# A change to a kernel

A Trainium2 kernel in raw Bass. Each change is traced through the code before it is run; then its result is given, and at the end why.

## The inputs

From the reference program:

~~~python
D_MODEL = 1024
BATCH = 1
SEQ = 256
DEPTH = 2
CHUNK = 64
HEAD_DIM = 64
ROT_DIM = HEAD_DIM // 4
ROPE_THETA = 500000.0
N_HEADS_A = 6
N_HEADS_B = 5
N_HEADS_C = 5
WIDTH_A = N_HEADS_A * HEAD_DIM
WIDTH_B = N_HEADS_B * HEAD_DIM
WIDTH_C = N_HEADS_C * HEAD_DIM
MIX_WIDTH = WIDTH_A + WIDTH_B + WIDTH_C
IDX_HEADS = 8
IDX_DIM = 64
TOPK_MAX = 256
PREV_CHUNKS = 8
BAND = (PREV_CHUNKS + 1) * CHUNK
REL_CLIP = 128
Q_BLOCK = 128
N_BRANCH = 3
FFN_HIDDEN = -(-8 * D_MODEL // (3 * 256)) * 256
RMS_EPS = 1e-6
FORGET_BIAS_LO = 2.0
FORGET_BIAS_HI = 6.0
SPLIT_SIZES = (WIDTH_A, WIDTH_A, WIDTH_A, IDX_HEADS * IDX_DIM, IDX_DIM, IDX_HEADS,
               3 * WIDTH_B, 3 * WIDTH_C, N_HEADS_C, N_BRANCH * D_MODEL)
IN_WIDTH = sum(SPLIT_SIZES)
N_MIXERS = 2
MOBA_HEADS = 16
MOBA_BLOCK = 256
MOBA_TOPK = 3
MOBA_Q_CHUNK = 32
DIL_GROUPS = ((128, 1), (512, 4), (2048, 16))
DIL_HEADS_PER_GROUP = 4
DIL_HEADS = DIL_HEADS_PER_GROUP * len(DIL_GROUPS)
DIL_BLOCK = 128
def setup_inputs(seed=0):
    out = dict(first_inputs(seed))
    for name, value in second_inputs(seed + 1).items():
        if name != "x":
            out[name + "_2"] = value
    return out
def setup_inputs(seed=0):
    import zlib
    import numpy as np
    out = dict(_drawn_inputs(seed))
    spreads = {}
    factors = {'ada_b': 3.32, 'norm1_g': 3.155}
    for name, (base, spread) in spreads.items():
        noise = np.random.default_rng([zlib.crc32(name.encode()), seed]).standard_normal(out[name].shape)
        drawn = base * np.exp(spread * noise) if base else spread * noise
        out[name] = __import__('jax').numpy.asarray(drawn.astype(out[name].dtype))
    for name, factor in factors.items():
        out[name] = (out[name] * factor).astype(out[name].dtype)
    return out
~~~

## The kernel

This version passes the check below. Parts that the changes do not touch are left out, as marked.

~~~python
from contextlib import ExitStack
import numpy as np
import concourse.bass as bass
from concourse import mybir
F32 = mybir.dt.float32
F32R = mybir.dt.float32r
I32 = mybir.dt.int32
ALU = mybir.AluOpType
ACT = mybir.ActivationFunctionType
AX_X = mybir.AxisListType.X
P = 128
S = 256
NT = S // P
D = 1024
KT = D // P
CW = 512
DEPTH = 2
DH = 64
# ... lines 19 to 27 left out
RMS_EPS, LN_EPS = 1e-6, 1e-5
# ... lines 29 to 43 left out
IN_W = GATE + 3 * D
N_PROJ = -(-PROJ_W // CW)
N_GATE = 3 * D // CW
PROJ_SRC = (0, QB, QB + 5 * DH, QB + 10 * DH, QB + 15 * DH, QB + 20 * DH, QB + 25 * DH, FC, PROJ_W)
PROJ_DST = (0, QB, KB, VB, QC, KC, VC, FC)
def proj_pieces(j):
    out = []
    for a, b, d in zip(PROJ_SRC, PROJ_SRC[1:], PROJ_DST):
# ... lines 52 to 57 left out
        else:
            out.append([lo - j * CW, d, hi - lo])
# ... lines 60 to 63 left out
FIRST_BANK = {(0, 2): 0, (0, 0): 1, (0, 3): 0, (0, 1): 1}
ADA_HOME = (("gates",) * 8 + ("mod",) * 2 + ("masks",) * 2, ("masks",) * 6 + ("gates",) * 4 + ("masks",) * 2)
NH = 5
NV = 5
UNIT_K = 2
SPLIT = 4
BRANCHES = ((0, "C"), (1, "C"), (0, "B"), (0, "A"), (1, "B"), (1, "A"))
BRANCH_K = {"A": (0, (0, 1, 2)), "B": (3, (0, 1, 2)), "C": (5, (3, 4, 5))}
BRANCH_TURNS = {21: 0, 23: 1, 24: 2, 25: 3}
def constants():
# ... lines 74 to 80 stand in the diff
    parts += [("causal", np.where(d >= 0, 0.0, NEG))]
    parts += [("band", np.where(k // CHUNK <= (P + p) // CHUNK, 0.0, NEG))]
    parts.append(("tri", np.where(P + p <= np.arange(3 * P)[None, :], 1 / SCALE, 0.0)))
    inv2 = (1.0 / (np.float32(10000.0) ** (np.arange(0, DH, 2, dtype=np.float32) / np.float32(DH)))).astype(np.float32)
    for t in range(NT):
        ang = ((t * P + p).astype(np.float32) * inv2[None]).astype(np.float32).astype(np.float64)
        parts.append((f"cc{t}", np.concatenate([np.cos(ang), np.cos(ang)], 1)))
        parts.append((f"ss{t}", np.concatenate([-np.sin(ang), np.sin(ang)], 1)))
    for g, (window, dil) in enumerate(DIL):
        parts.append((f"dil{g}", np.where((d >= 0) & (d <= window) & (d % dil == 0), 0.0, NEG)))
    at, cols = {}, 0
    for name, a in parts:
        at[name] = (cols, cols + a.shape[1])
        cols += a.shape[1]
    return np.concatenate([a for _, a in parts], 1).astype(np.float32), at
class Signal:
    def __init__(self, sem, name, book):
        self.sem, self.name, self.known, self.new = sem, name, book[0], book[1]
        self.count = 0
    def mark(self, event):
        self.count += 1
        self.new[self.name, event] = self.count
        return 1
    def at(self, event):
        return self.known[self.name, event] if self.known else 1
def plan():
    chunks, stream = [], []
    count = {"w": 0, "ada": 0, "vec": 0}
    pair = [0]
    def chunk(key, src, row0, ktiles, col0, ncols, steps=None):
        c = dict(key=key, kind="gemm", pair=pair[0] % 2, ncols=ncols, units=[])
        pair[0] += 1
        for k0 in range(0, ktiles, UNIT_K):
            n = min(UNIT_K, ktiles - k0)
            u = dict(kind="w", index=count["w"], n=n, ncols=ncols, src=(src, row0 + k0 * P, n, col0, ncols))
            u["tiles"] = [[(k0 + i, i)] for i in range(n)] if steps is None else steps[k0 // UNIT_K]
            count["w"] += 1
            c["units"].append(u)
        chunks.append(c)
# ... lines 120 to 124 left out
    def ada(l, c):
        units = []
        for i in range(KT // UNIT_K):
            units.append(dict(kind="ada", index=count["ada"], l=l, c=c, i=i))
            count["ada"] += 1
        return dict(key=("ada", l, c), kind="ada", units=units, bank=FIRST_BANK.get((l, c), c % 2))
    def norm1_g(l, half):
        return vec(("norm1_g", l, half), ("norm1_g", l), half * CW)
    def ada_vecs(l, c):
        vs = [vec(("ada_b", l, c), ("ada_b", l), c * CW)]
        if c in (2, 3):
            vs.append(norm1_g(l, c - 2))
        if c in (8, 9):
            vs.append(vec(("norm2_g", l, c - 8), ("norm2_g", l), (c - 8) * CW))
        return vs
    def put(c, vec_args=None):
        stream.extend(c["units"][:-1])
        if vec_args:
            stream.append(vec(*vec_args))
        stream.append(c["units"][-1])
    def phase(parts, adas, summed=True, lead=0, tail=0):
        units = [(l, c, n) for l, c in adas for n in range(KT // UNIT_K)]
        made = {}
        total = sum(-(-args[3] // UNIT_K) for _, args in parts) - lead - tail
        seen = sent = 0
        for vec_args, args in parts:
# ... lines 151 to 174 left out
    for l in range(DEPTH):
        parts = []
# ... lines 177 to 189 left out
        parts = []
# ... lines 191 to 203 left out
        parts = []
# ... lines 205 to 213 left out
        for cc in range(1 if l + 1 < DEPTH else 0, D // CW):
            put(chunk(("ffo", l, cc), ("w_ffn_out", l), 0, FFN // P, cc * CW, CW))
    stream.extend(vec(("final_g", h), ("final_g",), h * CW) for h in range(2))
    for i in range(2):
        heads = (MOBA_H, DIL_H)[i]
        w = 3 * heads * DH
        for j in range(-(-w // CW)):
            n = min(CW, w - j * CW)
            put(chunk(("qkv", i, j), (("moba_w_qkv", "dil_w_qkv")[i],), 0, KT, j * CW, n))
# ... lines 223 to 225 left out
        for j in range(DFF // CW):
            put(chunk(("mi", i, j), ("mlp_w_in", i), 0, KT, j * CW, CW))
# ... lines 228 to 232 left out
    for kind in ("ada", "w"):
# ... lines 234 to 236 left out
    for c in chunks:
        place = c["pair"] if c["kind"] == "gemm" else ("ada", c["bank"])
        c["before"] = last.get(place)
        last[place] = c["key"]
# ... lines 241 to 254 left out
def program(nc, ctx, dram, out, cat, book):
# ... lines 256 to 263 left out
    ada_ring = [i for i in ring if i["kind"] == "ada"]
    first_homes = ("rows",) * NPR + ("gates",) * NG + ("upper",) * NU
    def home_of(u):
        n = ada_ring.index(u)
        return first_homes[n] if n < len(first_homes) else ADA_HOME[u["l"]][u["c"]]
    for home, size in (("gates", NG), ("masks", NC), ("mod", 1), ("rows", NPR), ("upper", NU)):
# ... lines 270 to 277 left out
    def place(name, shape, dt=F32, at=None):
        size = int(np.prod(shape[1:])) * 4
        offset = plan_at[0] if at is None else at
        if at is None:
            plan_at[0] += -(-size // 32) * 32
        top.append(offset + size)
        t = nc.alloc_sbuf_tensor_at(name, list(shape), dt, offset=offset)
# ... lines 285 to 291 stand in the diff
    VEC, _ = place("row_vectors", [P, NV, CW])
    PROJ, union = place("proj_rows", [P, NT, PROJ_W])
    GATES, gates_at = place("gate_rows", [P, NT, 3 * D])
    ADA_G, _ = place("ada_units", [P, NG, UNIT_K, CW], at=gates_at)
    ADA_P, _ = place("ada_units_3", [P, NPR, UNIT_K, CW], at=union)
    assert NPR * UNIT_K * CW <= NT * PROJ_W
    AT, _ = place("turned_wide", [P, DFF // P, 2, S], F32R, at=union)
    TG, _ = place("ffn_tanh", [P, 2, NT, CW], at=union + FFN // P * 2 * S * 4)
# ... lines 300 to 305 stand in the diff
    def in_mod(name, shape):
        t, at = place(name, shape, at=free_at[0])
        free_at[0] = at + -(-int(np.prod(shape[1:])) * 4 // 32) * 32
        assert free_at[0] <= mod_at + 2 * D * 4
        return t
    QKT = in_mod("qk_turned", [P, 2, 2 * S])
    KIT = in_mod("idx_keys_turned", [P, S])
    IDX = in_mod("idx_scores", [P, 3 * P])
    KEY2 = IDX[:, 0:NT * P].rearrange("p (t n) -> p t n", t=NT)
    QKV, _ = place("qkv_rows", [P, NT, 3 * D], at=union)
    RTMP, _ = place("rotary_tmp", [P, 2, CW], at=union + DFF // P * 2 * S * 4)
    QKV_END = union + NT * 3 * D * 4
    QKT2, _ = place("qk_turned_2", [P, 3, 2 * S], at=QKV_END)
    PT2, _ = place("probs_turned_2", [P, 3, 3 * P], at=QKV_END + 3 * 2 * S * 4)
    plan_at[0] = -(-max(top) // 64) * 64
    SM, _ = place("scores", [P, 3, 3 * P])
    PT, pt_at = place("probs_turned", [P, 2, 3 * P])
    MB, mb_at = place("bias_masks", [P, HB, S])
    CM, cm_at = place("forget_masks", [P, HC, 3 * P])
    BT, _ = place("branch_turned", [P, 6, 2, S], F32R, at=mb_at)
    assert mb_at + 6 * 2 * S * 4 <= cm_at + HC * 3 * P * 4
    ADA_M, _ = place("ada_units_2", [P, NC, UNIT_K, CW], at=pt_at)
    assert pt_at + NC * UNIT_K * CW * 4 <= cm_at + HC * 3 * P * 4
    n_early, n_const = cat["inv"][1], cat["dil0"][0]
    CON, _ = place("constants", [P, n_const])
    DILM, _ = place("dilated_masks", [P, 3, S], at=cm_at)
    SMALL, _ = place("small", [P, 420])
    SQ = SM[:, :, :].rearrange("p a b -> p (a b)")[:, 0:NT * CW].rearrange("p (t n) -> p t n", t=NT)
    POS, _ = place("positions_int", [P, NT], I32)
    RB, _ = place("rel_rows", [DEPTH * HB, 2 * REL + 1], at=cm_at)
    RE, _ = place("rel_extended", [DEPTH * HB, 3 * P], at=cm_at + 2048)
    assert max(top) <= nc.sbuf_usable_end, (max(top), nc.sbuf_usable_end)
    scratch = nc.dram_tensor("rel_scratch", [DEPTH * HB, 3 * P], F32)
    def con(name):
        a, b = cat[name]
        return CON[:, a:b]
# ... lines 342 to 346 left out
    COND, CT = small(KT), small(KT)
# ... lines 348 to 352 left out
    SHIFT = ZN[:, 0:KT]
    MV, RSTD, NMR = small(4), small(2), small(2)
    BANK = [ctx.enter_context(nc.psum_tensor(f"bank{i}", [P, CW], F32)) for i in range(8)]
    SB_ = (4, 5)
    TQ, TP = 6, 7
    ONE = dict(score=1, turn=3, weigh=3, qk=QKT, pt=PT, n_pt=2, n_qk=2, sb=(SB_,), tp=(TP,), act_copies=False)
    TWO = dict(score=3, turn=5, weigh=7, qk=QKT2, pt=PT2, n_pt=3, n_qk=3, sb=(SB_, (0, 2)), tp=(TP, 3, 1), act_copies=True)
# ... lines 360 to 369 left out
    ada_in = {"gates": [sem(f"ada_in{i}") for i in range(NG)], "masks": [sem(f"ada_in_2_{i}") for i in range(NC)],
              "rows": [sem(f"ada_in_3_{i}") for i in range(NPR)], "upper": [sem(f"ada_in_4_{i}") for i in range(NU)],
              "mod": [sem("ada_in_5")]}
    vec_in = [sem(f"vec_in{i}") for i in range(NV)]
    x_in, c_in, pos_in, const_in, rel_in = (sem(n) for n in ("x_in", "c_in", "pos_in", "const_in", "rel_in"))
# ... lines 375 to 383 left out
    product = signal("product")
    drained = signal("drained")
    turned = signal("turned")
    turned_hi = signal("turned_hi")
    turned_lo = signal("turned_lo")
    rows = signal("rows")
# ... lines 390 to 406 left out
    def tile_rows(src):
        name, *ix = src
        a = dram[name]
        return a[ix[0]] if ix else (a[0] if len(a.shape) == 3 else a)
    def raw_ready(e, u):
        e.wait_ge(raw_in[u["slot"]], 16 * (u["turn"] + 1))
    def ada_raw(u):
# ... lines 414 to 419 stand in the diff
        v = vec_of[name]
        e.wait_ge(vec_in[v["index"] % NV], 16 * (v["index"] // NV + 1))
        return VEC[:, v["index"] % NV, 0:v["ncols"]]
    vectors = [i for i in stream if i["kind"] == "vec"]
    last_unit = {c["key"]: c["units"][-1]["index"] for c in chunks if c["kind"] == "gemm"}
    def freed_by(vec):
        what, *ix = vec["name"]
        if what == "norm1_g" and ix[0] == 0:
            return gained, ix[1]
        if what in ("norm1_g", "norm2_g"):
            return drained, ("ada", ix[0], ix[1] + (2 if what == "norm1_g" else 8))
        if what in ("ada_b", "b_in", "b_gate"):
            return drained, ({"ada_b": "ada", "b_in": "proj", "b_gate": "gate"}[what], *ix)
# ... lines 433 to 435 left out
    def _(sp):
        sp.dma_start(COND, dram["c"].rearrange("b (p k) -> (b p) k", p=P)).then_inc(c_in, 16)
        sp.dma_start(CON[:, 0:n_early], dram["constants"][:, 0:n_early]).then_inc(const_in, 16)
        for item in stream:
# ... lines 440 to 454 left out
            if item["kind"] == "ada":
# ... lines 456 to 464 left out
                src = dram["ada_w"][l].rearrange("(p k) n -> p k n", p=P)[:, i * UNIT_K:(i + 1) * UNIT_K, c * CW:(c + 1) * CW]
# ... lines 466 to 475 left out
        for t in range(NT):
            if t == 0:
                sp.wait_ge(rows.sem, rows.at(("h", ("end2", 1), 0, 1)))
# ... lines 479 to 483 left out
    def _(pool):
        def gain_rows(half):
            pool.wait_ge(x_in, 16)
            g = vec_ready(pool, ("norm1_g", 0, half))
            cols = slice(half * CW, (half + 1) * CW)
            for t in range(NT):
                ins = pool.tensor_tensor(O[:, t, cols], X[:, t, cols], g, ALU.mult)
# ... lines 491 to 493 left out
        def modulation_sum(u):
            pool.wait_ge(ada_in["mod"][0], 16 * (u["turn"] + 1))
            total = MOD[:, u["c"] * CW:(u["c"] + 1) * CW]
            for k in range(UNIT_K):
                kt = u["i"] * UNIT_K + k
                part = ada_raw(u)[:, k, :]
                ins = pool.tensor_scalar(part if kt else total, part, COND[:, kt:kt + 1], None, ALU.mult)
                if kt:
                    ins.then_inc(pool_chain.sem, pool_chain.mark(("scaled", u["c"], kt)))
                    pool.wait_ge(pool_chain.sem, pool_chain.at(("scaled", u["c"], kt)))
                    ins = pool.tensor_tensor(total, total, part, ALU.add)
                if k < UNIT_K - 1:
                    ins.then_inc(pool_chain.sem, pool_chain.mark(("added", u["c"], kt)))
                    pool.wait_ge(pool_chain.sem, pool_chain.at(("added", u["c"], kt)))
            ins.then_inc(ada_pooled.sem, ada_pooled.mark(u["index"]))
            pool.wait_ge(ada_pooled.sem, ada_pooled.at(u["index"]))
        pool.memset(FIRST[32:64, CW:2 * CW], 0.0).then_inc(cleared.sem, cleared.mark("shift"))
        pool.memset(FIRST[32:64, 2 * CW:4 * CW], 1.0 / 32).then_inc(cleared.sem, cleared.mark("ones"))
        pool.wait_ge(cleared.sem, cleared.at("ones"))
        gain_rows(0)
        pool.wait_ge(rows.sem, rows.at("cond"))
        for u in (i for i in ring if i["kind"] == "w"):
# ... lines 516 to 519 left out
            for b in range(n):
                pool.tensor_tensor(LO[:, s, b, 0:w], RAW[:, u["slot"], b, 0:w], HI_[:, s, b, 0:w].bitcast(F32),
                                   ALU.subtract).then_inc(lo_ready.sem, lo_ready.mark((u["index"], b)))
# ... lines 523 to 525 left out
    def _(pe):
# ... lines 527 to 535 left out
                pe.wait_ge(drained.sem, drained.at(c["before"]))
        def unit(c, i, A, tiles=range(NT), between=None):
            u = c["units"][i]
            if i == 0 and tiles[0] == 0 and c["before"] is not None:
# ... lines 540 to 556 left out
            elif i == len(c["units"]) - 1:
                ins.then_inc(product.sem, product.mark(("first tile", c["key"])))
# ... lines 559 to 569 left out
        def turn_tile(tag, src, n, ready):
# ... lines 571 to 575 left out
            for j in range(4):
                ins = pe.transpose(BANK[(TQ, TP)[n % 2]][:, j * P:(j + 1) * P],
                                   src[:, t, (4 * half + j) * P:(4 * half + j + 1) * P], con("ident"))
            ins.then_inc(turned.sem, turned.mark((tag, "tile", n)))
# ... lines 580 to 586 left out
                    turn_tile(tag, src, i, ready)
            for i in range(SPLIT):
                pe.wait_ge(turned_lo.sem, turned_lo.at((tag, "tile", 2 + i // 2)))
                unit(c, i, A, (1,))
        def ada_sum(c):
            _, l, n = c["key"]
            if c["before"] is not None and c["before"][1:] not in FIRST_BANK:
# ... lines 594 to 600 stand in the diff
                c = todo.pop(0)
                if c["kind"] == "ada":
                    ada_sum(c)
                else:
                    for i in range(len(c["units"])):
                        unit(c, i, A)
        def turn(tag, src, groups, n, ready, ntiles=KT):
# ... lines 608 to 612 left out
            for t in range(NT):
                for j in range(min(2, ntiles - 2 * g)):
                    ins = pe.transpose(BANK[(TQ, TP)[n % 2]][:, (j * NT + t) * P:(j * NT + t + 1) * P],
                                       src[:, t, (2 * g + j) * P:(2 * g + j + 1) * P], con("ident"))
            ins.then_inc(turned.sem, turned.mark((tag, g)))
        def sums():
            while todo and todo[0]["kind"] == "ada":
                ada_sum(todo.pop(0))
        def turn_and_start(tag, src, ready, A, ntiles=KT, turned_before=0, between=None):
# ... lines 622 to 631 left out
        def wide(tag, n, name, following):
# ... lines 633 to 635 left out
            for i in range(len(c["units"])):
                if i == 2 * last - 2:
                    turn_ffn(pe, turned, turned_lo, rows, drained, tag, last, width, BANK, TQ, TP, O, con)
# ... lines 639 to 642 left out
        def attention(tag, heads, src, weave, pipe):
# ... lines 644 to 656 left out
            def turn_head(h):
                if real(h):
# ... lines 659 to 662 left out
                    for at, cols in ((0, slice(S, S + P)), (P, slice(0, P)), (2 * P, slice(P, S))):
                        ins = pe.transpose(bank[:, at:at + P], SM[:, h % N_SM, cols], con("ident"))
                    ins.then_inc(p_in_psum.sem, p_in_psum.mark((tag, h)))
            for k in range(len(heads) + pipe["weigh"]):
                h = k - pipe["score"]
                if 0 <= h < len(heads) and h % 2 == 0:
# ... lines 669 to 673 left out
                    if h == 0 and heads[0]["kind"] == "I":
                        pe.wait_ge(drained.sem, drained.at(("ada", tag, (7, 9)[tag])))
# ... lines 676 to 684 left out
                if k < len(heads) and k % 2 == 0:
# ... lines 686 to 694 left out
                    for what, at in (("q", 0), ("k", S))[:2 if with_k else 1]:
                        for t in range(NT):
                            cols = KEY2[:, t, :] if one[what] == two[what] else src[:, t, one[what]:one[what] + 2 * DH]
                            ins = pe.transpose(BANK[TQ][:, at + t * P:at + (t + 1) * P], cols, con("ident"))
# ... lines 699 to 704 left out
                    weigh_head(k - pipe["weigh"])
                    weave(k)
                    turn_head(k - pipe["turn"])
        def x_rows(i):
            def ready(t, half):
                if t == 0:
                    return rows, ("h", "final" if i == 0 else ("end2", 0), 0, half)
# ... lines 712 to 731 stand in the diff
            n2_rows = lambda t, half, l=l: (rows, ("h", ("n2", l), t, half))
            if l == 0:
                tag = ("n1", l)
                c0, c1 = todo.pop(0), todo.pop(0)
                ready = lambda g: (rows, ("h", ("n1", 0), g // 2))
                turn(tag, O, range(4), 0, ready)
                turn(tag, O, range(4), 1, ready)
                pe.wait_ge(ada_used.sem, ada_used.at(shift0["units"][-1]["index"]))
                shift_sum(0, BANK[1])
                for i in (0, 1):
                    pe.wait_ge(turned_lo.sem, turned_lo.at((tag, i)))
                    unit(c0, i, HT)
                ada_sum(scale1)
                unit(c1, 0, HT)
                turn(tag, O, range(4), 2, ready)
                turn(tag, O, range(4), 3, ready)
                unit(c1, 1, HT)
                pe.wait_ge(ada_used.sem, ada_used.at(shift1["units"][-1]["index"]))
                shift_sum(1, BANK[SB_[1]])
                for c in (c0, c1):
                    for i in (2, 3):
                        pe.wait_ge(turned_lo.sem, turned_lo.at((tag, i)))
                        unit(c, i, HT)
            else:
                beginning(("n1", l), O, n1_rows, HT)
            gemms(HT, until=("proj",))
            heads = heads_one()
            pe.wait_ge(drained.sem, drained.at(("proj", l, N_PROJ - 1)))
            def weave(k, l=l):
# ... lines 761 to 764 left out
                if k < 4 * N_GATE:
                    unit(by_key["gate", l, k // 4], k % 4, HT)
# ... lines 767 to 769 left out
            def turn_heads(l, n):
# ... lines 771 to 773 left out
                for m, kt in enumerate(((6, 7), (4, 5), (3,), (0, 1), (2,))[n]):
                    for t in range(NT):
                        ins = pe.transpose(BANK[TQ][:, (m * NT + t) * P:(m * NT + t + 1) * P], O[:, t, kt * P:(kt + 1) * P], con("ident"))
                ins.then_inc(turned.sem, turned.mark((("o", l), n)))
            def branch_unit(l, cc, b, u):
                pe.wait_ge(turned_lo.sem, turned_lo.at((("o", l), {"C": (1, 0), "B": (2, 1), "A": (3, 4)}[b][u])))
                unit(by_key["branch", l, cc, b], u, HT if b == "A" else BT)
            def forget_products(l, c):
                if c == 0:
                    pe.wait_ge(rows.sem, rows.at(("logf", l)))
                    pe.wait_ge(late_const_in, 16)
                    lf = LF.rearrange("p (t h) -> p t h", t=NT)
                    pe.matmul(BANK[TP][:, 0:HC], con("tri")[:, P:2 * P], lf[:, 0, :], start=True, stop=True)
                    pe.matmul(BANK[TP][:, HC:2 * HC], con("tri")[:, S:3 * P], lf[:, 0, :], start=True, stop=False)
                    pe.matmul(BANK[TP][:, HC:2 * HC], con("tri")[:, P:S], lf[:, 1, :], start=False, stop=True)\
                        .then_inc(forget.sem, forget.mark((l, "cols")))
                    return
                pe.wait_ge(rows.sem, rows.at(("forget cols", l) if c == 1 else ("forget mask", l, c - 2)))
                pe.matmul(BANK[TP][:, 0:S], LF[:, c - 1:c].to_broadcast([P, P]), con("tri")[:, P:3 * P], start=True, stop=False)
                pe.matmul(BANK[TP][:, 0:S], LF[:, HC + c - 1:HC + c].to_broadcast([P, P]), con("tri")[:, 0:S], start=False, stop=True)\
# ... lines 794 to 813 left out
            for j in range(n_ff):
                if j < n_ff:
                    for what in ("ffg", "ffu"):
# ... lines 817 to 822 left out
                        if what == "ffg" and j:
                            turn_ffn(pe, turned, turned_lo, rows, drained, ("a", l), j - 1, min(CW, FFN - (j - 1) * CW) // P, BANK, TQ, TP, O, con)
            wide(("a", l), n_ff, "ffo", (("n1", 1), O, n1_rows) if l + 1 < DEPTH else (("x", 0), X, x_rows(0)))
        for i in range(2):
# ... lines 827 to 836 left out
            for j in range(DFF // CW):
                if j:
# ... lines 839 to 841 left out
                    turn_ffn(pe, turned, turned_lo, rows, drained, ("a2", i), j - 1, CW // P, BANK, TQ, TP, O, con)
            wide(("a2", i), DFF // CW, "mo", (("x", 1), X, x_rows(1)) if i == 0 else None)
        assert not todo
    def product_ready(e, key):
        c = by_key[key]
        if c["kind"] == "ada":
            e.wait_ge(product.sem, product.at(key))
# ... lines 849 to 856 left out
    def tile_ready(e, key, t):
        if t == 0:
            e.wait_ge(product.sem, product.at(("first tile", key)))
# ... lines 860 to 863 left out
    def _(act):
# ... lines 865 to 876 left out
        def prep_chunk(key, ahead=NH):
            prep(last_unit[key] + 1 + ahead)
        def turn_hi(tag, A, ntiles=KT, order=None, part=slice(None)):
            for m, g in list(enumerate(order or range(-(-ntiles // 2))))[part]:
                n = min(2, ntiles - 2 * g)
                act.wait_ge(turned.sem, turned.at((tag, g)))
                act.activation(A[:, 2 * g:2 * g + n, 0, :], BANK[(TQ, TP)[m % 2]][:, 0:n * S].rearrange("p (k s) -> p k s", k=n),
                               ACT.Copy).then_inc(turned_hi.sem, turned_hi.mark((tag, g)))
        def first_hi(half):
            act.wait_ge(rows.sem, rows.at(("shift", half)))
            for g in (2 * half, 2 * half + 1):
                act.wait_ge(turned.sem, turned.at((("n1", 0), g)))
# ... lines 889 to 892 left out
        def turn_hi_ffn(tag, j, n):
            for t in range(NT):
                act.wait_ge(turned.sem, turned.at((tag, j, t)))
                act.activation(AT[:, 4 * j:4 * j + n, 0, t * P:(t + 1) * P], BANK[(TQ, TP)[t]][:, 0:n * P].rearrange("p (k s) -> p k s", k=n),
                               ACT.Copy).then_inc(turned_hi.sem, turned_hi.mark((tag, j, t)))
        def turn_hi_tile(tag, A, n):
            t, half = n // 2, n % 2
            act.wait_ge(turned.sem, turned.at((tag, "tile", n)))
# ... lines 901 to 903 left out
        def squares(tag, half, event, tiles=range(NT), banks=None):
# ... lines 905 to 912 left out
        def bring_root_table(tag):
            act.activation(NMR[:, 0:1], con("eps")[:, 0:1], ACT.Sqrt).then_inc(act_chain.sem, act_chain.mark(("table", tag)))
        def root(tag, dst, src, eps, scale):
            act.wait_ge(rows.sem, rows.at(("var", tag)))
# ... lines 917 to 933 left out
        def heads_hi(l, n):
            act.wait_ge(turned.sem, turned.at((("o", l), n)))
# ... lines 936 to 989 left out
        act.wait_ge(cleared.sem, cleared.at("ones"))
        act.wait_ge(rows.sem, rows.at("cleared"))
        act.dma_start(FIRST[0:1, :], dram["ada_b"][0:1, 0:4 * CW]).then_inc(first_bias_in, 16)
        act.wait_ge(const_in, 16)
        bring_root_table(("n1", 0))
        act.wait_ge(x_in, 16)
        for half in range(2):
            squares(("n1", 0), half, (act_side, "cond"))
        root(("n1", 0), RSTD, STAT[:, 0:NT], 0, 1.0 / D)
        for what, dst in (("sin", SIN), ("cos", COS)):
            act.wait_ge(rows.sem, rows.at(what))
            act.activation(dst, dst, ACT.Sin).then_inc(act_side.sem, act_side.mark(what))
        act.wait_ge(rows.sem, rows.at("rel"))
        act.dma_start(scratch[:, :], RE[:, :]).then_inc(scratch_in, 16)
        prep(2)
        for l in range(DEPTH):
# ... lines 1006 to 1012 left out
            for j in range(N_PROJ):
                prep_chunk(("proj", l, j))
                if j == 3:
                    prep_chunk(("proj", l, j), NH + 2)
                    act.wait_ge(rows.sem, rows.at(("keys", l)))
# ... lines 1018 to 1022 left out
                if (l, j) == (1, 0):
                    act.wait_ge(ada_used.sem, ada_used.at(by_key["ada", 1, 5]["units"][-1]["index"]))
# ... lines 1025 to 1030 left out
            def weave(k, l=l):
                if k == 1:
                    act.wait_ge(rows.sem, rows.at(("nabs", l)))
                    act.activation(ZE, ZA, ACT.Exp).then_inc(act_side.sem, act_side.mark(("ze", l)))
                if k == 2:
                    act.wait_ge(rows.sem, rows.at(("zu", l)))
# ... lines 1037 to 1070 left out
        for i in range(2):
# ... lines 1072 to 1075 left out
            if i == 1:
                act.wait_ge(rows.sem, rows.at("group_max"))
                act.activation(MX[:, 0:3 * 4 * NT], NM[:, 0:3 * 4 * NT], ACT.Exp, scale=-1.0)\
                    .then_inc(act_side.sem, act_side.mark("group_exp"))
            turn_hi(("o2", i), HT, len(heads) * DH // P)
            prep_chunk(("wo", i, 0))
            across_norm(("wo", i, 1), ("mid", i), False, ("m", i))
            for j in range(DFF // CW):
                prep_chunk(("mi", i, j))
                banks = product_ready(act, ("mi", i, j))
                if j >= 2:
                    act.wait_ge(rows.sem, rows.at(("a2", i, j - 2)))
# ... lines 1088 to 1098 left out
    def _(dve):
        v = nc.vector
        step = [0]
        def link(ins):
            step[0] += 1
            ins.then_inc(chain.sem, chain.mark(step[0]))
            dve.wait_ge(chain.sem, step[0])
# ... lines 1106 to 1108 left out
        def say(ins, event):
            tell(ins, rows, event)
        pos_in_stream = {}
        for n, i in enumerate(ring):
            if i["kind"] == "w":
                pos_in_stream[i["index"]] = n
        ada_units = [(n, i) for n, i in enumerate(ring) if i["kind"] == "ada" and i["home"] != "mod"]
        ada_done = [0]
# ... lines 1117 to 1122 stand in the diff
            return not earlier or earlier[-1] in ada_drained
        def ada_upto(n):
            while ada_done[0] < len(ada_units) and ada_units[ada_done[0]][0] < n:
                _, u = ada_units[ada_done[0]]
                if u["i"] == 0:
                    if not may_begin(u["l"], u["c"]):
                        return
                ada_done[0] += 1
                cols = slice(u["c"] * CW, (u["c"] + 1) * CW)
                dve.wait_ge(ada_in[u["home"]][u["slot"]], 16 * (u["turn"] + 1))
                raw = ada_raw(u)
                partial = BANK[SB_[by_key["ada", u["l"], u["c"]]["bank"]]][:, :]
                for k in range(UNIT_K):
                    kt = u["i"] * UNIT_K + k
                    if kt == 0 and (u["l"], u["c"]) in ((0, 3), (0, 1)):
                        dve.wait_ge(cleared.sem, cleared.at("ones"))
                        dve.wait_ge(first_bias_in, 16)
                        link(v.scalar_tensor_tensor(partial, raw[:, k, :], COND[:, kt:kt + 1], FIRST[:, cols], ALU.mult, ALU.add))
                        continue
# ... lines 1142 to 1151 stand in the diff
            cols = slice(c * CW, (c + 1) * CW)
            b = vec_ready(dve, ("ada_b", l, c))
            bank = product_ready(dve, key)[0]
            ada_drained.append(key)
            name = {2: "norm1_g", 3: "norm1_g", 8: "norm2_g", 9: "norm2_g"}.get(c)
            if name is None:
                tell(v.tensor_tensor(MOD[:, cols], bank[:, :], b, ALU.add), drained, key)
# ... lines 1159 to 1161 left out
            tell(v.scalar_tensor_tensor(MOD[:, cols], bank[:, :], 1.0, g, ALU.add, ALU.mult), drained, key)
# ... lines 1163 to 1168 left out
        def after(key):
            i = order.index(key) + 1
            while i < len(order) and order[i][0] == "ada":
# ... lines 1172 to 1174 left out
        def turn_lo(tag, A, ntiles=KT, order=None, part=slice(None)):
            for m, g in list(enumerate(order or range(-(-ntiles // 2))))[part]:
                n = min(2, ntiles - 2 * g)
                dve.wait_ge(turned_hi.sem, turned_hi.at((tag, g)))
                tell(v.tensor_tensor(A[:, 2 * g:2 * g + n, 1, :], BANK[(TQ, TP)[m % 2]][:, 0:n * S].rearrange("p (k s) -> p k s", k=n),
                                A[:, 2 * g:2 * g + n, 0, :].bitcast(F32), ALU.subtract),
                    turned_lo, (tag, g))
        def turn_lo_ffn(tag, j, n):
            for t in range(NT):
                dve.wait_ge(turned_hi.sem, turned_hi.at((tag, j, t)))
                tell(v.tensor_tensor(AT[:, 4 * j:4 * j + n, 1, t * P:(t + 1) * P], BANK[(TQ, TP)[t]][:, 0:n * P].rearrange("p (k s) -> p k s", k=n),
                                AT[:, 4 * j:4 * j + n, 0, t * P:(t + 1) * P].bitcast(F32), ALU.subtract),
                    turned_lo, (tag, j, t))
        def turn_lo_tile(tag, A, n):
# ... lines 1189 to 1191 left out
            tell(v.tensor_tensor(part[:, :, 1, :], BANK[(TQ, TP)[n % 2]][:, :].rearrange("p (k s) -> p k s", k=4),
                                 part[:, :, 0, :].bitcast(F32), ALU.subtract), turned_lo, (tag, "tile", n))
        def scaled(half, coef, tiles=range(NT), to=None):
            for t in tiles:
                cols = slice(half * CW, (half + 1) * CW)
                ins = v.tensor_tensor(to[t][:, :] if to else O[:, t, cols], X[:, t, cols], MOD[:, coef + half * CW:coef + (half + 1) * CW], ALU.mult)
            link(ins)
        def root_of_squares(tag):
            for half in range(2):
                dve.wait_ge(act_side.sem, act_side.at(("squares", tag, half)))
            say(v.tensor_tensor(STAT[:, 0:NT], STAT[:, 0:NT], STAT[:, 2:2 + NT], ALU.add), ("var", tag))
            dve.wait_ge(act_side.sem, act_side.at(("root", tag)))
            link(v.reciprocal(RR[:, 0:NT], RSTD))
        def first_rows(half):
            cols = slice(half * CW, (half + 1) * CW)
            scale = ("ada", 0, 2 + half)
            dve.wait_ge(gained.sem, gained.at(half))
            bank = product_ready(dve, scale)[0]
            for t in range(NT):
                ins = v.scalar_tensor_tensor(O[:, t, cols], bank[:, :], RR[:, t:t + 1], O[:, t, cols], ALU.mult, ALU.mult)
            say(ins, ("h", ("n1", 0), half))
            ada_drained.append(scale)
        def first_shift(half):
            shift = ("ada", 0, half)
            bank = product_ready(dve, shift)[0]
            say(v.tensor_copy(SHIFT[:, 4 * half:4 * half + 4], bank[:, 4 * half:4 * half + 4]), ("shift", half))
            ada_drained.append(shift)
# ... lines 1219 to 1242 left out
        def across_rms(key, gain, factor, tag, coef, shift, next_tag):
# ... lines 1244 to 1250 left out
            def norm(t):
# ... lines 1252 to 1263 left out
                for half, bank in ((0, first), (1, second)):
                    cols = slice(half * CW, (half + 1) * CW)
                    if coef is not None:
                        say(v.scalar_tensor_tensor(O[:, t, cols], bank[:, :], RR[:, t:t + 1],
                                                   MOD[:, shift + half * CW:shift + (half + 1) * CW], ALU.mult, ALU.add),
# ... lines 1269 to 1271 left out
                    ins = v.scalar_tensor_tensor(X[:, t, cols], bank[:, :], RR[:, t:t + 1], g, ALU.mult, ALU.mult)
                    if t:
                        vec_free(("final_g", half), ins)
                    else:
                        say(ins, ("h", tag, t, half))
# ... lines 1277 to 1279 left out
        def attention(tag, heads, mask_of, weave, pipe, outputs, late=None):
# ... lines 1281 to 1291 left out
            for k in range(len(heads) + pipe["weigh"]):
                weave(k)
                h = k - pipe["score"]
                if 0 <= h < len(heads):
                    hd = heads[h]
                    if hd["kind"] == "I":
                        dve.wait_ge(act_side.sem, act_side.at(("keys", tag)))
                        dve.wait_ge(exped.sem, exped.at((tag, h)))
                        for t, cols in ((1, slice(0, S)), (0, slice(S, S + P))):
                            acc = IDX[:, cols]
                            if h == 0:
                                prev = con("band")[:, 0:S] if t else con("band")[:, P:S]
                            else:
                                prev = acc
                            ins = v.scalar_tensor_tensor(acc, SM[:, h % N_SM, cols], PROJ[:, t, WI + h:WI + h + 1], prev, ALU.mult, ALU.add)
# ... lines 1307 to 1331 left out
                tell(v.tensor_tensor(O[:, :, hd["o"]:hd["o"] + DH], bank[:, 384:512].rearrange("p (t d) -> p t d", t=NT),
                                RR[:, m:m + 2].unsqueeze(2).to_broadcast([P, NT, DH]), ALU.mult),
                    head_out, (tag, h))
            return put
        link(v.memset(FIRST[0:32, CW:4 * CW], 0.0))
        say(v.memset(FIRST[64:128, CW:4 * CW], 0.0), "cleared")
        dve.wait_ge(c_in, 16)
# ... lines 1339 to 1344 stand in the diff
            say(v.tensor_copy(RE[:, S:3 * P], RB[:, 2 * REL:2 * REL + 1].to_broadcast([DEPTH * HB, P])), "rel")
            dve.wait_ge(pos_in, 16)
            dve.wait_ge(const_in, 16)
            link(v.tensor_copy(POSF, POS[:, :]))
            for t in range(NT):
                link(v.tensor_scalar(ANG[:, 8 * t:8 * t + 8], con("inv"), POSF[:, t:t + 1], None, ALU.mult))
            magic = float(1.5 * 2 ** 23)
            two_pi = 2 * np.pi
            c1 = float(np.float32(6.28125))
            c2 = float(np.float32(round((two_pi - c1) * 2 ** 21) / 2 ** 21))
            c3 = float(np.float32(two_pi - c1 - c2))
# ... lines 1356 to 1360 left out
            pi_in = float(np.nextafter(np.float32(np.pi), np.float32(0)))
            say(v.tensor_scalar(SIN, RED, pi_in, -pi_in, ALU.min, ALU.max), "sin")
            link(v.tensor_scalar(KR, RED, float(np.pi / 2), -float(two_pi), ALU.is_gt, ALU.mult))
            link(v.scalar_tensor_tensor(RED, RED, float(np.pi / 2), KR, ALU.add, ALU.add))
            say(v.tensor_scalar(COS, RED, pi_in, -pi_in, ALU.min, ALU.max), "cos")
# ... lines 1366 to 1373 left out
        for l in range(DEPTH):
# ... lines 1375 to 1388 left out
            def rope(col, n, l, event=None):
                for t in range(NT):
# ... lines 1391 to 1399 left out
                    v.tensor_tensor(x1, a, b, ALU.subtract)
                    ins = v.tensor_tensor(x2, c, d, ALU.add)
                    if t == NT - 1 and event:
                        say(ins, event)
# ... lines 1404 to 1451 left out
            def weave(k, l=l):
# ... lines 1453 to 1458 left out
                if k == 3:
                    dve.wait_ge(forget.sem, forget.at((l, "cols")))
# ... lines 1461 to 1596 left out
        for i in range(2):
# ... lines 1598 to 1657 left out
            for j in range(DFF // CW):
                key = ("mi", i, j)
                dve.wait_ge(act_side.sem, act_side.at(("relu", i, j)))
                if j >= 2:
                    dve.wait_ge(turned.sem, turned.at((("a2", i), j - 2, 1)))
# ... lines 1663 to 1670 left out
def turn_ffn(pe, turned, turned_lo, rows, drained, tag, j, n, BANK, TQ, TP, O, con):
    signal_, event = (drained, ("ffu", tag[1], j)) if tag[0] == "a" else (rows, (*tag, j))
    pe.wait_ge(signal_.sem, signal_.at(event))
    for t in range(NT):
# ... lines 1675 to 1679 left out
        ins.then_inc(turned.sem, turned.mark((tag, j, t)))
def unit_index(key):
    chunks, _ = plan()
# ... lines 1683 to 1705 left out
~~~

## The check

Each version is built for the chip and then run in the instruction-level simulator with its race detector on. The run must end, and the outputs must be finite and agree with the reference within bounds. A version can fail by a data race, a semaphore race, a deadlock, NaN or inf, wrong values, a read of memory that it has not written, or a refusal by the build. The simulator fills memory that was never written with NaN and refuses most reads of bytes that still belong to an earlier tile.

## Change 1, to the kernel above

~~~diff
--- before.py
+++ after.py
@@ -74,7 +74,7 @@
     p = np.arange(P)[:, None]
     k = np.arange(S)[None, :]
     d = P + p - k
-    parts = [("ident", np.eye(P)), ("ones", np.ones((P, P))), ("eps", np.tile(np.array([[RMS_EPS, LN_EPS]]), (P, 1)))]
+    parts = [("ident", np.eye(P)), ("eps", np.tile(np.array([[RMS_EPS, LN_EPS]]), (P, 1)))]
     rot = DH // 4
     inv = np.float32(500000.0) ** (-np.arange(0, rot, 2, dtype=np.float32) / np.float32(rot))
     parts.append(("inv", np.tile(inv.astype(np.float32)[None], (P, 1))))
@@ -285,7 +285,10 @@
         return t, offset
     X, _ = place("x_rows", [P, NT, D])
     O, _ = place("o_rows", [P, NT, D])
-    HT, turned_at = place("turned", [P, KT + 1, 2, S], F32R)
+    HT, turned_at = place("turned", [P, KT, 2, S], F32R)
+    SUM_LO, _ = place("sum_low", [P, CW], F32R)
+    ONES_R, _ = place("ones_rounded", [P, P], F32R)
+    ONES = ONES_R[:, :].bitcast(F32)
     RAW, _ = place("raw_units", [P, NR, UNIT_K, CW])
     HI_, _ = place("hi_units", [P, NH, UNIT_K, CW], F32R)
     LO, _ = place("lo_units", [P, NH, UNIT_K, CW], F32R)
@@ -300,6 +303,7 @@
     RT, _ = place("mlp_relu", [P, 2, NT, CW], at=union + DFF // P * 2 * S * 4)
     one_end = union + max(FFN // P * 2 * S * 4 + 2 * NT * CW * 4, NT * (PROJ_W + 3 * D) * 4)
     MOD, mod_at = place("mod_rows", [P, 6 * D], at=-(-one_end // 64) * 64)
+    SUM_HI, _ = place("mod_rounded", [P, 6 * D], F32R, at=mod_at)
     ADA_U, _ = place("ada_units_4", [P, NU, UNIT_K, CW], at=mod_at + 6 * CW * 4)
     FIRST, _ = place("first_biases", [P, 4 * CW], at=turned_at + 4 * 2 * S * 4)
     free_at = [mod_at]
@@ -414,6 +418,8 @@
         if u["home"] == "mod":
             return MOD[:, 10 * CW:12 * CW].rearrange("p (k n) -> p k n", k=UNIT_K)
         return {"gates": ADA_G, "masks": ADA_M, "rows": ADA_P, "upper": ADA_U}[u["home"]][:, u["slot"], :, :]
+    def in_two(l, c):
+        return (l, c) not in FIRST_BANK and ADA_HOME[l][c] != "mod"
     def ada_done_by(u):
         return ada_pooled if u["home"] == "mod" else ada_used
     def vec_ready(e, name):
@@ -594,7 +600,12 @@
                 pair_free(c)
             by = ada_done_by(c["units"][-1])
             pe.wait_ge(by.sem, by.at(c["units"][-1]["index"]))
-            pe.matmul(BANK[SB_[c["bank"]]][:, :], con("ones"), MOD[:, n * CW:(n + 1) * CW],
+            if in_two(l, n):
+                pe.matmul(BANK[SB_[c["bank"]]][:, :], ONES_R[:, :], SUM_HI[:, n * CW:(n + 1) * CW], start=True, stop=False)
+                pe.matmul(BANK[SB_[c["bank"]]][:, :], ONES_R[:, :], SUM_LO[:, :], start=False, stop=True)\
+                    .then_inc(product.sem, product.mark(c["key"]))
+                return
+            pe.matmul(BANK[SB_[c["bank"]]][:, :], ONES[:, :], MOD[:, n * CW:(n + 1) * CW],
                       start=True, stop=True).then_inc(product.sem, product.mark(c["key"]))
         def gemms(A, n=None, until=None):
             while todo and (todo[0]["key"][0] in until or todo[0]["kind"] == "ada"):
@@ -712,20 +723,21 @@
                 return vec_used, ("final_g", half) if i == 0 else ("ln_mlp_b", 0, half)
             return ready
         pe.wait_ge(const_in, 16)
+        pe.wait_ge(rows.sem, rows.at("ones"))
         def shift_sum(half, bank):
             for j in range(4):
-                ins = pe.matmul(bank[:, 4 * half + j:4 * half + j + 1], MOD[:, half * CW + j * P:half * CW + (j + 1) * P], con("ones")[:, 0:1],
+                ins = pe.matmul(bank[:, 4 * half + j:4 * half + j + 1], MOD[:, half * CW + j * P:half * CW + (j + 1) * P], ONES[:, :][:, 0:1],
                                 start=half == 1 and j == 0, stop=j == 3)
             ins.then_inc(product.sem, product.mark(("ada", 0, half)))
         scale0, shift0, scale1, shift1 = (todo.pop(0) for _ in range(4))
         pe.wait_ge(cleared.sem, cleared.at("ones"))
         pe.wait_ge(rows.sem, rows.at("cleared"))
         pe.wait_ge(first_bias_in, 16)
-        pe.matmul(BANK[0][:, :], con("ones")[0:64, :], FIRST[0:64, 2 * CW:3 * CW], start=True, stop=False)
+        pe.matmul(BANK[0][:, :], ONES[:, :][0:64, :], FIRST[0:64, 2 * CW:3 * CW], start=True, stop=False)
         for j in range(4):
-            pe.matmul(BANK[1][:, j:j + 1], FIRST[0:1, j * P:(j + 1) * P], con("ones")[0:1, 0:1], start=j == 0, stop=False)
+            pe.matmul(BANK[1][:, j:j + 1], FIRST[0:1, j * P:(j + 1) * P], ONES[:, :][0:1, 0:1], start=j == 0, stop=False)
         pe.wait_ge(ada_used.sem, ada_used.at(scale0["units"][-1]["index"]))
-        pe.matmul(BANK[0][:, :], con("ones"), MOD[:, 2 * CW:3 * CW], start=False, stop=True)\
+        pe.matmul(BANK[0][:, :], ONES[:, :], MOD[:, 2 * CW:3 * CW], start=False, stop=True)\
             .then_inc(product.sem, product.mark(scale0["key"]))
         for l in range(DEPTH):
             n1_rows = lambda t, half: (rows, ("h", ("n1", 1), t, half))
@@ -1117,6 +1129,7 @@
         ada_pending = []
         ada_order = [c["key"] for c in chunks if c["kind"] == "ada"]
         ada_drained = []
+        in_two_done = []
         def may_begin(l, c):
             bank = by_key["ada", l, c]["bank"]
             earlier = [key for key in ada_order[:ada_order.index(("ada", l, c))] if by_key[key]["bank"] == bank]
@@ -1142,10 +1155,17 @@
                     if kt == 0:
                         link(v.tensor_scalar(partial, raw[:, k, :], COND[:, kt:kt + 1], None, ALU.mult))
                         continue
-                    total = MOD[:, cols] if kt == KT - 1 else partial
+                    total = MOD[:, cols] if kt == KT - 1 and not in_two(u["l"], u["c"]) else partial
                     ins = v.scalar_tensor_tensor(total, raw[:, k, :], COND[:, kt:kt + 1], partial, ALU.mult, ALU.add)
                     if k < UNIT_K - 1:
                         link(ins)
+                if u["i"] == KT // UNIT_K - 1 and in_two(u["l"], u["c"]):
+                    link(ins)
+                    link(v.tensor_copy(SUM_HI[:, cols], partial))
+                    if in_two_done:
+                        dve.wait_ge(product.sem, product.at(in_two_done[-1]))
+                    in_two_done.append(("ada", u["l"], u["c"]))
+                    ins = v.tensor_tensor(SUM_LO[:, :], partial, SUM_HI[:, cols].bitcast(F32), ALU.subtract)
                 tell(ins, ada_used, u["index"])
         def ada_drain(key):
             _, l, c = key
@@ -1339,6 +1359,8 @@
         dve.wait_ge(act_side.sem, act_side.at("cond"))
         link(v.scalar_tensor_tensor(COND, CT, 1.0, COND, ALU.add, ALU.mult))
         say(v.tensor_scalar(COND, COND, 0.5, None, ALU.mult), "cond")
+        dve.wait_ge(const_in, 16)
+        say(v.tensor_scalar(ONES_R[:, :], con("ident"), 0.0, 1.0, ALU.mult, ALU.add), "ones")
         def tables():
             dve.wait_ge(rel_in, 16)
             link(v.tensor_copy(RE[:, 0:S], RB[:, 1:S + 1]))
~~~

### Trace

1. The hunks, in order.
- `constants()`: the "ones" block leaves; later columns of `cat` shift down by 128.
- Placement: `HT` shrinks from `KT + 1` to `KT` tiles; new `SUM_LO` [128, 512] F32R and `ONES_R` [128, 128] F32R; `ONES` is its F32 view.
- `SUM_HI` [128, 6144] F32R is placed at `mod_at`, on the bytes of `MOD`.
- `in_two(l, c)`: true outside `FIRST_BANK` and outside home "mod".
- `ada_sum`: two accumulating F32R matmuls into `BANK[SB_[bank]]`, mark on `product`; other chunks use `ONES`.
- TensorE start: new wait on `rows` "ones"; four uses of `con("ones")` become `ONES`.
- `in_two_done` list on VectorE.
- `ada_upto`: the last sum stays in PSUM `partial`; copy to `SUM_HI`, wait on `product`, subtract into `SUM_LO`, mark `ada_used`.
- VectorE start: wait on `const_in`, write `ONES_R`, mark `rows` "ones".

2. Constants. `n_early`, `n_const` and `con()` all come from `cat`, so the shift carries through. "ident" is the first part and lies in `CON[:, 0:n_early]`, the DMA that adds 16 to `const_in`. Every printed `con("ones")` is replaced in the diff.

3. Space. `HT` loses 2·256·4 = 2048 bytes per partition, `SUM_LO` adds 2048, `ONES_R` adds 512, `CON` loses 128·4 = 512. The net is 0, and all sizes are multiples of 32. `SUM_HI` has the extent of `MOD`. `FIRST` spans `turned_at` + 8192 to + 16384, which is exactly the end of the shrunken `HT`, so it does not reach `SUM_LO`.

4. Is tile 8 of `HT` still used? Printed uses take `KT` tiles or fewer; branch "A" uses tiles 0 to 2 by `BRANCH_K`, and "B", "C" go to `BT`. The bodies of `heads_hi` and `unit` are left out. No printed line indexes tile 8.

5. `ONES_R`. The writer is `tensor_scalar(ONES_R, con("ident"), 0.0, 1.0, mult, add)`, giving 1.0 on all 128×128 elements from a finite input, after `dve.wait_ge(const_in, 16)`. TensorE is the only reader and begins with `pe.wait_ge(rows.sem, rows.at("ones"))`. Can that wait close a cycle? Before the mark VectorE waits on `c_in`, `act_side` "cond" and `const_in`, all ahead of any TensorE result. The added mark shifts later `rows` counts by one, and `at()` reads them from the book. Neighbours: "cond" writes `COND`, `tables()` writes `RE`, neither shares bytes. The first readers use the F32 view of bytes written under the same tensor.

6. Which chunks are in two? Layer 0: c = 0 to 3 are in `FIRST_BANK`, c = 8, 9 have home "mod" (eight "gates" come first), so c = 4, 5, 6, 7, 10, 11. Layer 1: all twelve. The bank is c % 2, so `BANK[4]` or `BANK[5]`.

7. The last unit on VectorE, for (0, 4): i = 3, kt = 6 and 7. At kt = 6, `total` is `partial`, linked. At kt = 7, `total` is now `partial` as well: output and one input in PSUM, fp32, in place as at kt = 1 to 6. The Trainium skill, "PSUM — Partial Sum Buffer", allows one PSUM tensor input per VectorE instruction and 4-byte writes; each new instruction has one. `link(ins)` orders kt = 7 before the copy, and `link(tensor_copy)` orders the copy before the subtract reads `SUM_HI[:, cols]`. `ins` is rebound, so each instruction carries one increment. The pattern PSUM minus `.bitcast(F32)` into F32R has the same operand kinds as `turn_lo`.

8. PSUM bank against TensorE. The first matmul overwrites the bank that holds `partial`. It follows `pe.wait_ge(by.sem, by.at(last unit))`, and that mark now sits on the subtract, the last reader of `partial`; the copy finished earlier through its link. Both `SUM_HI` and `SUM_LO` are covered by the same mark. The next chunk on that bank starts only when `may_begin` finds the earlier one in `ada_drained`.

9. `SUM_LO` is one buffer for both banks. (0, first): `in_two_done` is empty, no wait, no earlier reader. Each later chunk waits on `product.at(previous)`, marked on the second matmul, which is the reader of `SUM_LO`. Last trip, layer 1: same wait on the seventeenth entry. The overwrite is ordered. Does the wait hang? TensorE must reach `ada_sum(previous)` without needing VectorE work placed after the wait. With two banks, the previous chunk can be undrained when the next ends. At the start the first in-two chunk has no wait, and `scale1`, `shift_sum` are outside the scheme. The placement of ada chunks among gemm chunks (lines 151 to 174) and the calls of `ada_upto` are left out. The printed lines show no cycle.

10. `SUM_HI` against `MOD`, two names on one range. Write under `SUM_HI` at the point where the old code wrote `MOD[:, cols]`, one linked instruction later, so whatever ordered that write orders this one. TensorE reads `SUM_HI[:, n*CW:(n+1)*CW]`, same name and columns. `ada_drain` then waits in `product_ready` on the second matmul and writes `MOD[:, cols]`, so readers such as `scaled` find bytes written under `MOD`.

11. Does a drain read `MOD` before writing it? For c = 8, 9 (layer 1) and c = 2, 3 (layer 1) the lines 1159 to 1161 are left out; line 1162 reads `bank` and `g` and writes `MOD[:, cols]`. Nothing printed reads `MOD[:, cols]` between the copy and that write. Home "mod" units stage in `MOD[:, 10*CW:12*CW]` by DMA and are read under `MOD`; (0, 10) and (0, 11) write there no earlier than before.

12. Matmuls. Stationary [128, 128] F32R, moving [128, 512] F32R, output 512 fp32 columns, one bank. `start=True` then `start=False`: the first clears the bits and overwrites, the second adds. The Trainium skill, "TensorE: Matmul & The Clock Gate", states that matmuls start and end in program order, so the mark on the second covers the first. No other group opens in that bank between them.

13. Values. hi = round(partial), lo = round(partial − hi); ones·hi + ones·lo sums over partitions to the former total, short of the rounding of lo, which is second order. The factor 3.32 on `ada_b` and 3.155 on `norm1_g` enters at the drain, unchanged.

14. Weighing. No printed line shows a fault. The riskiest new access is the overwrite of the shared `SUM_LO`, closed by `dve.wait_ge(product.sem, product.at(in_two_done[-1]))`. What stays open is a hang on that wait or a use of `HT` tile 8 in omitted lines, both only possible. The version should pass.

Verdict before the run: it passes the check (chance of passing: 77 in 100).

### Result

The version passed the check. It also gave the right result on a Trainium2 chip.

## Why change 1 passed

A near version read memory that it had not written, or went out of bounds:

~~~text
RuntimeError: Attempt to read data for sbuf tensor ones_54 (id: 11) accessed memory that's potentially conflicting with
  - ones_rounded_53 (line 284, 
~~~

From that version to this one:

~~~diff
--- before.py
+++ after.py
@@ -288,6 +288,6 @@
     HT, turned_at = place("turned", [P, KT, 2, S], F32R)
     SUM_LO, _ = place("sum_low", [P, CW], F32R)
-    ONES_R, ones_at = place("ones_rounded", [P, P], F32R)
-    ONES, _ = place("ones", [P, P], at=ones_at)
+    ONES_R, _ = place("ones_rounded", [P, P], F32R)
+    ONES = ONES_R[:, :].bitcast(F32)
     RAW, _ = place("raw_units", [P, NR, UNIT_K, CW])
     HI_, _ = place("hi_units", [P, NH, UNIT_K, CW], F32R)
~~~

The change depended most on the name under which the ones matrix is read. It has one writer, `v.tensor_scalar(ONES_R[:, :], con("ident"), 0.0, 1.0, ALU.mult, ALU.add)`. The fp32 matmuls read it through `ONES = ONES_R[:, :].bitcast(F32)`, a view of that same tensor, after `pe.wait_ge(rows.sem, rows.at("ones"))`.

The near version used `place("ones", [P, P], at=ones_at)`, a second tensor on the same 512 bytes per partition with no write of its own. The message names both: a read of `ones_54` conflicting with `ones_rounded_53`. The reader was likely the first matmul into `BANK[0]`.

The rule comes from the check and the message: bytes belong to the tensor that last wrote them, and most reads under another name are refused. The bytes held 1.0, so a chip would likely have computed correctly (not run).

`SUM_HI` and `MOD` also share bytes, but each printed read follows a write under its own name: `tensor_copy(SUM_HI[:, cols], partial)` before the matmul, and `ada_drain` writing `MOD[:, cols]` afterwards. The single `SUM_LO` is guarded by `dve.wait_ge(product.sem, product.at(in_two_done[-1]))`.

The trace in hindsight. Step 5 decided it by noting that the F32 view reads bytes written under the same tensor; steps 9 and 10 closed `SUM_LO` and `SUM_HI`. Step 14 ranked `SUM_LO` as riskiest, while the near version broke at `ONES`.

Step 5, "begins with `pe.wait_ge(rows.sem, rows.at("ones"))`": that wait is second, after `pe.wait_ge(const_in, 16)`, though still ahead of the first matmul.

Step 13, "enters at the drain": for the four `FIRST_BANK` chunks `ada_b` enters through `FIRST`, and layer 0's `norm1_g` through `gain_rows`.

Steps 4, 9 and 11 rested on left-out lines. The pass settles them for this run: no out-of-bounds access on `HT`, no hang on the `product` wait, no refused read of `MOD`.

To carry over. When a change needs one SBUF range in two dtypes, check that each read goes through the tensor that last wrote those bytes. A `.bitcast` view keeps the writer's tensor, while a second `place(..., at=...)` needs its own write before the simulator accepts most reads of it.
